# A change to a kernel

A Trainium2 kernel in raw Bass. Each change is traced through the code before it is run; then its result is given, and at the end why.

## The inputs

From the reference program:

~~~python
D_MODEL = 1024
BATCH = 1
SEQ = 512
DEPTH = 2
DEC_BATCH = 8
DEC_SEQ = 4
PAST_LEN = 2048
PAGE_SIZE = 128
HEAD_DIM = 64
N_Q_HEADS = 12
N_KV_HEADS = 4
GQA_GROUP = N_Q_HEADS // N_KV_HEADS
WINDOW = 128
Q_BLOCK = WINDOW
ROPE_THETA = 10000.0
CONV_CH = N_Q_HEADS * HEAD_DIM
CONV_W = 3
N_MEM = 256
N_X_HEADS = 4
X_DIM = N_X_HEADS * HEAD_DIM
D_FF = 4 * D_MODEL
N_MIXERS = 2
N_ATT_LAYERS = (DEPTH + 1) // 2
N_CONV_LAYERS = DEPTH // 2
ATT_IN = N_Q_HEADS * HEAD_DIM + 2 * N_KV_HEADS * HEAD_DIM + X_DIM
CONV_IN = 3 * CONV_CH + X_DIM
MIX_OUT = CONV_CH + X_DIM
EPS = 1e-6
NEG = -1e30
kernel_name = "hybrid_swa_sink_shortconv_memxattn_step"
_drawn_inputs = setup_inputs
def setup_inputs(seed: int = 0) -> dict:
    key = jax.random.key(seed)
    ks = jax.random.split(key, 24)
    f32 = jnp.float32
    def nrm(k, shape, scale=1.0):
        return jax.random.normal(k, shape, f32) * scale
    def gain(k, shape):
        return 1.0 + 0.05 * jax.random.normal(k, shape, f32)
    return {
        "x_prompt": nrm(ks[0], (BATCH, SEQ, D_MODEL)),
        "x_sample": nrm(ks[1], (DEC_BATCH, DEC_SEQ, D_MODEL)),
        "mem_prompt": nrm(ks[2], (BATCH, N_MEM, D_MODEL)),
        "cache_swa_k": nrm(ks[3], (N_ATT_LAYERS, DEC_BATCH, WINDOW, N_KV_HEADS, HEAD_DIM)),
        "cache_swa_v": nrm(ks[4], (N_ATT_LAYERS, DEC_BATCH, WINDOW, N_KV_HEADS, HEAD_DIM)),
        "state_conv": nrm(ks[5], (N_CONV_LAYERS, DEC_BATCH, CONV_W - 1, CONV_CH)),
        "cache_mem_k": nrm(ks[6], (DEPTH, DEC_BATCH, N_MEM, N_X_HEADS, HEAD_DIM)),
        "cache_mem_v": nrm(ks[7], (DEPTH, DEC_BATCH, N_MEM, N_X_HEADS, HEAD_DIM)),
        "norm_mix": gain(ks[8], (DEPTH, D_MODEL)),
        "w_in_att": nrm(ks[9], (N_ATT_LAYERS, D_MODEL, ATT_IN), D_MODEL ** -0.5),
        "q_norm_att": gain(ks[10], (N_ATT_LAYERS, HEAD_DIM)),
        "k_norm_att": gain(ks[11], (N_ATT_LAYERS, HEAD_DIM)),
        "sinks": nrm(ks[12], (N_ATT_LAYERS, N_Q_HEADS), 0.5),
        "w_in_conv": nrm(ks[13], (N_CONV_LAYERS, D_MODEL, CONV_IN), D_MODEL ** -0.5),
        "conv_w": nrm(ks[14], (N_CONV_LAYERS, CONV_W, CONV_CH), CONV_W ** -0.5),
        "norm_mem": gain(ks[15], (DEPTH, D_MODEL)),
        "w_mem_kv": nrm(ks[16], (DEPTH, D_MODEL, 2 * X_DIM), D_MODEL ** -0.5),
        "q_norm_x": gain(ks[17], (DEPTH, HEAD_DIM)),
        "k_norm_x": gain(ks[18], (DEPTH, HEAD_DIM)),
        "w_out": nrm(ks[19], (DEPTH, MIX_OUT, D_MODEL), MIX_OUT ** -0.5),
        "norm_mlp": gain(ks[20], (DEPTH, D_MODEL)),
        "w_up": nrm(ks[21], (DEPTH, D_MODEL, D_FF), D_MODEL ** -0.5),
        "w_down": nrm(ks[22], (DEPTH, D_FF, D_MODEL), D_FF ** -0.5),
    }
def setup_inputs(seed=0):
    import zlib
    import numpy as np
    out = dict(_drawn_inputs(seed))
    spreads = {}
    factors = {'q_norm_att': 5.609, 'sinks': 8.0, 'q_norm_x': 8.0}
    for name, (base, spread) in spreads.items():
        noise = np.random.default_rng([zlib.crc32(name.encode()), seed]).standard_normal(out[name].shape)
        drawn = base * np.exp(spread * noise) if base else spread * noise
        out[name] = __import__('jax').numpy.asarray(drawn.astype(out[name].dtype))
    for name, factor in factors.items():
        out[name] = (out[name] * factor).astype(out[name].dtype)
    return out
~~~

## The kernel

This version passes the check below. Parts that the changes do not touch are left out, as marked.

~~~python
from contextlib import ExitStack
import numpy as np
import concourse.bass as bass
from concourse import mybir
D = 1024
SEQ = 512
SB, ST = 8, 4
NS = SB * ST
NT = SEQ + NS
HALF = NT // 2
KC = D // 128
NMEM = 256
HD = 64
NQH, NKV, NXH = 12, 4, 4
GRP = NQH // NKV
CONVC = NQH * HD // 128
FF = 4 * D
GROUPS = FF // D
WROW = 2 * GRP * ST
QROW = 32
PAST = 2048
EPS = 1e-6
# ... lines 23 to 29 stand in the diff
Q_MLP1 = Q_OUT1 + 2
QUADS = Q_MLP1 + 4 * GROUPS
C_G = 0
C_HG = C_G + 48
# ... lines 34 to 48 stand in the diff
    f32, f32r = mybir.dt.float32, mybir.dt.float32r
    ALU, ACT = mybir.AluOpType, mybir.ActivationFunctionType
    base = [(nc.sbuf_base + 63) // 64 * 64]
    def place(name, shape, dt=f32, at=None):
        size = int(np.prod(shape[1:])) * 4
        where = base[0] if at is None else at
        if at is None:
            base[0] += (size + 31) // 32 * 32
            assert base[0] <= nc.sbuf_usable_end, (name, base[0], nc.sbuf_usable_end)
        return nc.alloc_sbuf_tensor_at(name, shape, dt, offset=where), where
    X, _ = place("x_res", [128, KC, NT])
    act_hl, at_act = [], []
    for i in range(2):
        hi, where = place(f"act{i}_hi", [128, KC, NT], f32r)
        lo, _ = place(f"act{i}_lo", [128, KC, NT], f32r)
        act_hl.append((hi, lo))
        at_act.append(where)
    z0, _ = place("z0", [128, 12, NT], at=at_act[1])
    sm1, _ = place("sm1", [128, 6, 260], at=at_act[1] + 12 * NT * 4)
    z1, _ = place("z1", [128, 2, NT], at=at_act[0])
    at_v = at_act[0] + 2 * NT * 4
    vconv, _ = place("vconv", [128, 2, SEQ + 8], at=at_v)
    at_s = at_v + 2 * (SEQ + 8) * 4
    sconv, _ = place("sconv", [128, CONVC, SB, ST + 2], at=at_s)
    oconv, _ = place("oconv", [128, CONVC, NT], at=at_s + CONVC * SB * (ST + 2) * 4)
    qpad1, _ = place("qpad1", [128, 2, SB, QROW], at=at_s + CONVC * (SB * (ST + 2) + NT) * 4)
    Zs = [z0, z1]
    NORM_TO = [0, 1, 1, 0]
    stage, _ = place("w_stage", [128, 2, KC, DUO])
    w_hi, _ = place("w_hi", [128, 2, KC, DUO], f32r)
# ... lines 79 to 91 stand in the diff
    con, _ = place("con", [128, C_N])
    nsink, _ = place("nsink", [128, 16])
    memk, _ = place("memk", [128, 2, 2, NMEM])
    memv, _ = place("memv", [128, 2, 2, NXH * HD])
    vp, at_vp = place("vp", [128, 4, NKV * HD])
    vn, _ = place("vn", [128, NKV * HD])
    ocross, _ = place("ocross", [128, 2, NT], at=at_vp)
# ... lines 99 to 108 stand in the diff
    with ExitStack() as ctx:
        def sem(name):
            return ctx.enter_context(nc.semaphore(name))
        zps = [ctx.enter_context(nc.psum_tensor(f"zps{i}", [128, 2, 512], f32)) for i in range(2)]
        tps = ctx.enter_context(nc.psum_tensor("tps", [128, 2, 512], f32))
# ... lines 114 to 127 stand in the diff
        v_t, v_out = sem("v_t"), sem("v_out")
        ch = sem("dve_chain")
        u_sq, u_hi, u_lo = sem("u_sq"), sem("u_hi"), sem("u_lo")
        g_s, g_max, g_exp, g_r, g_p, g_pv, g_t, g_pt, g_o, g_ohi, g_olo = (
            sem("g_" + s) for s in ("s", "max", "exp", "r", "p", "pv", "t", "pt", "o", "ohi", "olo"))
        qp_rdy, kt_new = sem("qp_rdy"), sem("kt_new")
        c_o, c_tail, c_read, c_hi, c_lo = (sem("c_" + s) for s in ("o", "tail", "read", "hi", "lo"))
        b_out, kp_out, win_out, vn_out, stored = (sem(s) for s in ("b_out", "kp_out", "win_out", "vn_out", "stored"))
        y_out, st_rdy = sem("y_out"), sem("st_rdy")
        ident = con[:, C_IDENT:C_IDENT + 128]
        head_sum, token_sum = con[:, C_SUM:C_SUM + 32], con[:, C_SUM + 32:C_SUM + 64]
        eps = con[:, C_EPS:C_EPS + 1]
        def gain(norm, k):
            return con[:, C_G + 8 * norm + k:C_G + 8 * norm + k + 1]
# ... lines 142 to 147 left out
        def wide(ap2d, cols):
            return ap2d[:, 0:cols].rearrange("p (h t) -> p h t", h=2)
        def zp(slot, n=HALF):
            return zps[slot][:, :, 0:n]
        def full(eng, q, p):
            eng.wait_ge(z_full[p % 2], q * 2 + (p // 2 + 1))
        def taken(eng, q, p):
            eng.wait_ge(z_free[p % 2], q * 2 + (p // 2 + 1))
# ... lines 156 to 178 stand in the diff
        GR += [("sx", 1, 0)] + [("xp", 1, hf) for hf in range(4)]
        NGR = len(GR)
        def pairs(j):
            return {"swa": 3, "ss": 2, "sx": 1, "xp": 2}[GR[j][0]]
# ... lines 183 to 204 left out
        J_SX = [GR.index(("sx", l, 0)) for l in range(2)]
# ... lines 206 to 212 left out
        for j, (kind, a, b) in enumerate(GR):
# ... lines 214 to 227 left out
        XCOL = 512 - 16 * SB
# ... lines 229 to 261 left out
        def slot(j):
            return j % 3 if j < G_L1 else j % 2 * 2
        L1 = range(G_L1, len(GR))
        EARLY = 3
        block = ctx.enter_context(nc.Block())
        @block.sync
# ... lines 268 to 275 stand in the diff
                        sp.wait_ge(w_los[d], q)
                        sp.dma_start(stage[:, d].rearrange("p k n -> p (k n)"),
                                     wst.rearrange("a p k n -> (a p) (k n)")[bass.ds(q * 256 + d * 128, 128), :]
# ... lines 279 to 285 stand in the diff
            sp.wait_ge(ld["vb"], 16)
            sp.dma_start(o_vs.rearrange("b s d -> s b d"), vb[ST:128, :, :]).then_inc(win_out, 16)
            sp.wait_ge(r_out, 2)
            sp.dma_start(o_kp, z0[:, 0:2, SEQ - 128:SEQ]).then_inc(kp_out, 16)
            sp.wait_ge(kt_new, 2)
            sp.dma_start(o_ks, kt[:, :, :, ST:132]).then_inc(win_out, 16)
            sp.wait_ge(v_out, 6)
            sp.dma_start(o_vn, vn[0:NS, :]).then_inc(vn_out, 16)
            sp.dma_start(o_vp, vp[:, 3, :]).then_inc(vn_out, 16)
            weights(Q_OUT0 + 1, QUADS)
        @block.tensor
        def _(pe):
            tfree, ofree = [None], [None]
# ... lines 299 to 312 stand in the diff
                    if ready is not None:
                        pe.wait_ge(*ready(j))
                    for i, (w_, r_) in enumerate(((w_hi, hi), (w_hi, lo), (w_lo, hi))):
                        for h in range(parts):
                            mm = pe.matmul(zps[slot][:, h, 0:n], w_[:, d, k, w:w + 128],
                                           r_[:, k, c0 + h * n:c0 + (h + 1) * n],
                                           start=(j == 0 and i == 0), stop=(j == KC - 1 and i == 2))
                    if j == KC - 1:
# ... lines 321 to 330 stand in the diff
                for i in range(2):
                    for half in range(2):
                        r = slice(64 * half, 64 * half + 64)
                        mm = pe.matmul(tps[:, half, i * w:(i + 1) * w], con[r, C_SEL + 128 * i:C_SEL + 128 * (i + 1)],
# ... lines 335 to 341 stand in the diff
                pe.wait_ge(s_inv, n)
                spread_quarters(cols).then_inc(s_spread, 1)
                tfree[0] = (s_rstd, n)
            def headsum(n):
                pe.wait_ge(n_sq, n + 1)
                take(tfree)
                quarter_sums(head_sum, tmp[:, n % 2, :], norm_cols(n)).then_inc(n_ms, 1)
            def headspread(n):
# ... lines 350 to 352 left out
            def midway(*calls):
                def between(j, mm):
                    if j == KC // 2 - 1:
                        for f, args in calls:
                            f(*args)
# ... lines 358 to 371 stand in the diff
                pe.transpose(ops[0:NS, 1, 0:128], z0[:, 10 + c, SEQ:NT], ident).then_inc(v_t, 1)
                ofree[0] = (v_out, 5 + c)
            def score_pair(j, p):
# ... lines 375 to 508 left out
            def mlp_group(q, l, u0, first=None, stat=None):
                for m in range(8):
                    panel(q + m // 4, m % 4, *act_hl[1 - l], ready=first if m == 0 else None,
                          between=midway((colspread, (stat, NT))) if m == 1 and stat else None)
# ... lines 513 to 516 left out
            def mlp(q0, l, first, stat):
                mlp_group(q0, l, 32 * l, first, stat)
                with pe.Fori(1, GROUPS) as g:
# ... lines 520 to 550 stand in the diff
            mlp(Q_MLP0, 0, normed(1), 3)
            def chunk_read(k, mm):
                if k < EARLY:
                    mm.then_inc(c_read, 1)
            def between_sx(k, _mm):
                mm = values_sx(1, (k,), (0, 1))
                if k == SB - 1:
                    mm.then_inc(g_o, 1)
# ... lines 559 to 579 left out
        def _(dve):
            chained = [0]
            def link(ins):
                chained[0] += 1
                ins.then_inc(ch, 1)
                dve.wait_ge(ch, chained[0])
            def split_lo(q, d):
                dve.wait_ge(w_his[d], q + 1)
                dve.tensor_tensor(w_lo[:, d], stage[:, d], w_hi[:, d].bitcast(f32), ALU.subtract).then_inc(w_los[d], 1)
            def split_next(q, p):
                if p % 2 == 0 and next_duo(q, p):
                    split_lo(*next_duo(q, p))
            def take_scaled(q, p, out, cols=NT):
                full(dve, q, p)
# ... lines 594 to 607 stand in the diff
                dve.wait_ge(n_sd, n + 1)
                dve.reciprocal(tmp[:, 3, 0:cols // 4], tmp[:, 2, 0:cols // 4]).then_inc(n_inv, 1)
            def head_norm(n):
                kind, l, i = NORMS[n]
                cols = norm_cols(n)
                dve.wait_ge(n_spread, n + 1)
                taken(dve, *norm_panel(n))
                src = norm_src(n)
                dst = memk[:, l, i, :] if kind == "mem" else src
                dve.scalar_tensor_tensor(out=wide(dst, cols), in0=wide(src, cols), scalar=hgain(norm_gain(n)),
                                         in1=tps[:, :, 0:cols // 2], op0=ALU.mult, op1=ALU.mult).then_inc(n_out, 1)
            def turned_memv(n):
                l, c = n // 2, n % 2
                dve.wait_ge(v_t, n + 1)
                dve.tensor_copy(memv[:, l, :, c * 128:(c + 1) * 128], ops[:, :, 0:128]).then_inc(v_out, 1)
            def norm_lo(n, k, norm):
                dve.wait_ge(a_his, 8 * n + k + 1)
                hi, lo = act_hl[NORM_TO[n]]
                dve.scalar_tensor_tensor(out=lo[:, k, :], in0=X[:, k, :], scalar=gain(norm, k),
                                         in1=hi[:, k, :].bitcast(f32), op0=ALU.mult, op1=ALU.subtract).then_inc(a_los, 1)
# ... lines 628 to 697 left out
            def mlp_group(q, l, u0, first=False, stat=None, then=None):
# ... lines 699 to 711 left out
                for m in range(8):
                    split_next(q + (2 + m // 4), m % 4)
                    residual(q + 2, m)
                    if then:
                        taken(dve, q + 2 + m // 4, m % 4)
                        norm_lo(then[0], m, then[1])
            def mlp(q0, l, stat, then):
                mlp_group(q0, l, 32 * l, first=l == 0, stat=stat)
# ... lines 720 to 776 stand in the diff
            mlp(Q_MLP0, 0, 3, (2, 1))
            def mixer_lo(n):
                c = O1_ORDER[n]
                dve.wait_ge(c_hi, n + 1)
                src = oconv[:, c, :] if c < 6 else ocross[:, c - 6, :]
                dve.tensor_tensor(act_hl[1][1][:, c, :], src, act_hl[1][0][:, c, :].bitcast(f32), ALU.subtract).then_inc(c_lo, 1)
# ... lines 783 to 836 left out
        def _(act):
            sd_free = [None]
            def copy(out, in_, **kw):
                return act.activation(out, in_, ACT.Copy, **kw)
            def split_hi(q, d, first=False):
                act.wait_ge(w_in[d], q * 16 + 16)
                if not first:
                    act.wait_ge(z_full[1], q * 2 + (d - 1))
                copy(w_hi[:, d], stage[:, d]).then_inc(w_his[d], 1)
            def split_next(q, p):
                if p % 2 == 0 and next_duo(q, p):
                    split_hi(*next_duo(q, p), first=isinstance(q, int) and next_duo(q, p)[0] == 0)
# ... lines 849 to 854 left out
            def root_tokens(n, cols):
                w = cols // 4
                root(tps[:, 0, 0:w], tmp[:, 2, 0:w], D, s_full, n, s_sd, (s_inv, n))
            def root_heads(n):
                w = norm_cols(n) // 4
                root(tps[:, 0, 0:w], tmp[:, 2, 0:w], HD, n_ms, n + 1, n_sd, (n_inv, n + 1))
            def square(n):
                taken(act, *norm_panel(n))
                if n >= 2:
                    act.wait_ge(n_ms, n - 1)
                act.activation(tmp[:, n % 2, 0:norm_cols(n)], norm_src(n), ACT.Square).then_inc(n_sq, 1)
            def norm_hi(n, k, norm):
                copy(act_hl[NORM_TO[n]][0][:, k, :], X[:, k, :], scale=gain(norm, k)).then_inc(a_his, 1)
# ... lines 868 to 919 left out
            def mlp_group(q, l, u0, first=False, stat=None, then=None, last=False):
# ... lines 921 to 930 left out
                for m in range(8):
# ... lines 932 to 935 left out
                    if last:
                        taken(act, q + 2 + m // 4, m % 4)
                        act.dma_start(yT[:, m, :], X[:, m, :]).then_inc(y_out, 16)
            def mlp(q0, l, stat, then, last):
                mlp_group(q0, l, 32 * l, first=l == 0, stat=stat)
                with act.Fori(1, GROUPS - 1) as g:
# ... lines 942 to 1005 stand in the diff
            out_proj(Q_OUT0, 1, 2)
            mlp(Q_MLP0, 0, 3, (2, 1), False)
            def mixer_hi(n):
# ... lines 1009 to 1013 left out
                copy(act_hl[1][0][:, c, :], oconv[:, c, :] if c < 6 else ocross[:, c - 6, :]).then_inc(c_hi, 1)
# ... lines 1015 to 1044 left out
        def _(pool):
            n_chain = [0]
            def link(ins):
                n_chain[0] += 1
# ... lines 1049 to 1056 stand in the diff
                    if k == 0:
                        link(pool.tensor_tensor(pacc[:, 0:cols], x, x, ALU.mult))
                        continue
                    link(pool.tensor_tensor(psq[:, 0:cols], x, x, ALU.mult))
                    ins = pool.tensor_tensor(pacc[:, 0:cols], pacc[:, 0:cols], psq[:, 0:cols], ALU.add)
# ... lines 1062 to 1068 stand in the diff
                    ins = pool.tensor_copy(dst[r, h // 2, :, h * 4:h * 4 + 4],
                                           src(h // 2)[r, SEQ:NT].rearrange("p (b t) -> p b t", b=SB))
                ins.then_inc(qp_rdy, 1)
            def scale(j):
                kind, a, b = GR[j]
                at, w = slot(j), width(j)
                pool.wait_ge(g_r, j + 1)
                for u in range(2 * pairs(j)):
                    if scaled_by(j, u) == "dve":
                        continue
                    ins = pool.tensor_scalar(sm[at][:, u, 0:w], sm[at][:, u, 0:w], st[:, at, 2, u:u + 1], None, ALU.mult)
                    if kind != "ss":
                        ins.then_inc(g_p, 1)
                if kind == "ss":
                    link(ins)
                    for u in range(2 * pairs(j)):
                        own = sm[at][:, u, 128:132].unsqueeze(1).broadcast_to([128, SB, ST])
# ... lines 1086 to 1107 stand in the diff
            for r in range(8):
                pool.wait_ge(r_sw[r % 2], 64 * (r // 2 + 1))
                z, other = z0[:, r, :], tmp[:, 4 + r % 2, :]
                pool.tensor_tensor(z, z, cs[:, 0, :], ALU.mult)
# ... lines 1112 to 1117 stand in the diff
            pool.wait_ge(n_out, N_QX[0] + 2)
            pool.memset(qs[:, :, :, :], 0.0)
            link(pool.memset(qpad0[:, :, :, :], 0.0))
            for c in range(6):
                for hf in range(2):
                    r, at = slice(64 * hf, 64 * hf + 64), (hf * GRP + c % GRP) * ST
                    ins = pool.tensor_copy(qs[r, c // GRP, :, at:at + ST],
                                           z0[r, 2 + c, SEQ:NT].rearrange("p (b t) -> p b t", b=SB))
            ins.then_inc(qp_rdy, 1)
# ... lines 1127 to 1163 left out
def kernel(**inputs):
# ... lines 1165 to 1168 left out
        return w.reshape(KC, 128, -1, DUO).transpose(2, 1, 0, 3)
    def feat(a):
        return a.reshape(-1, KC, 128).transpose(2, 1, 0)
    order = [(2 * hp + hf) * GRP + g for hp in range(2) for g in range(GRP) for hf in range(2)]
# ... lines 1173 to 1180 stand in the diff
            parts.append(x["w_up"][l][:, g * D:(g + 1) * D])
            parts.append(x["w_down"][l][g * D:(g + 1) * D])
    mlp(0)
    wc = x["w_in_conv"][0]
    cc = CONVC * 128
    cols = [wc[:, 3 * cc:]]
# ... lines 1187 to 1190 left out
    wst = np.concatenate([duos(p) for p in parts], axis=0)
    assert wst.shape[0] == 2 * QUADS
    con = np.zeros((128, C_N), np.float32)
# ... lines 1194 to 1215 left out
    for half in range(2):
# ... lines 1217 to 1219 left out
    half = HD // 2
# ... lines 1221 to 1224 left out
    rope = np.stack([np.tile(cos, (4, 1)), np.concatenate([-sin, sin, -sin, sin])], axis=1).astype(np.float32)
# ... lines 1226 to 1257 left out
    cs = r["o_cs"].transpose(2, 3, 1, 0).reshape(1, SB, 2, cc)
    return tuple(np.ascontiguousarray(a) for a in
                 (y[:SEQ].reshape(1, SEQ, D), y[SEQ:].reshape(SB, ST, D), kp, vp, cp, mk, mv, ks, vs, cs))
~~~

## The check

Each version is built for the chip and then run in the instruction-level simulator with its race detector on. The run must end, and the outputs must be finite and agree with the reference within bounds. A version can fail by a data race, a semaphore race, a deadlock, NaN or inf, wrong values, a read of memory that it has not written, or a refusal by the build. The simulator fills memory that was never written with NaN and refuses most reads of bytes that still belong to an earlier tile.

## Change 1, to the kernel above

~~~diff
--- before.py
+++ after.py
@@ -23,7 +23,7 @@
 NEG = -1e30
 SCALE = HD ** -0.5
 DUO = 256
-Q_MEM, Q_ATT, Q_OUT0 = 0, 2, 5
+Q_MEM, Q_ATT, Q_OUT0 = (0, 2), (1, 3, 4), 5
 Q_MLP0 = 7
 Q_CONV = Q_MLP0 + 4 * GROUPS
 Q_OUT1 = Q_CONV + 5
@@ -34,15 +34,15 @@
 C_CW = C_HG + 6
 C_SINK = C_CW + 18
 C_SROW = C_SINK + 12
-C_IDENT = C_SROW + 4
-C_SEL = C_IDENT + 128
-C_SUM = C_SEL + 256
-C_MASKP = C_SUM + 64
+C_EPS = C_SROW + 4
+C_SUM = C_EPS + 1
+C_SEL = C_SUM + 64
+C_IDENT = C_SEL + 256
+C_MASKP = C_IDENT + 128
 C_MASKS = C_MASKP + 256
 C_BLK = C_MASKS + 132
 C_ST = C_BLK + 2 * SB
-C_EPS = C_ST + 96
-C_ZERO = C_EPS + 1
+C_ZERO = C_ST + 96
 C_N = C_ZERO + 1
 def build_kernel(nc, xT, memT, wst, cst, rope, swakT, swav, xkT, xv, yT, o_kp, o_vp, o_cp, o_mk, o_mv,
                  o_ks, o_vs, o_vn, o_cs):
@@ -79,13 +79,15 @@
     w_lo, _ = place("w_lo", [128, 2, KC, DUO], f32r)
     rstd, at_rstd = place("rstd", [128, NT])
     ptx, _ = place("ptx", [128, 2, 256], at=at_rstd)
+    mem_rstd, _ = place("mem_rstd", [128, NMEM])
     psq, at_psq = place("psq", [128, NT])
     pacc, _ = place("pacc", [128, NT])
-    msq, _ = place("msq", [128, KC, NMEM])
+    mem1_lo, _ = place("mem1_lo", [128, KC, NMEM], f32r)
     sm0, _ = place("sm0", [128, 6, 260], at=at_psq)
     sm2, _ = place("sm2", [128, 6, 260], at=at_psq + 6 * 260 * 4)
     sm = [sm0, sm1, sm2]
     tmp, at_tmp = place("tmp", [128, 6, NT])
+    msq, _ = place("msq", [128, KC, NMEM], at=at_tmp)
     qs, _ = place("qs", [128, 2, SB, QROW], at=at_tmp)
     qpad0, _ = place("qpad0", [128, 2, SB, QROW], at=at_tmp + 2 * SB * QROW * 4)
     pts, _ = place("pts", [128, 2, 4 * 128], at=at_tmp + 4 * SB * QROW * 4)
@@ -99,10 +101,12 @@
     kt, at_kt = place("kt", [128, 2, SB, 132])
     memx, _ = place("memx", [128, KC, NMEM], at=at_kt)
     vb, at_vb = place("vb", [128, SB, NKV * HD])
+    mem1_hi, _ = place("mem1_hi", [128, KC, NMEM], f32r, at=at_vb)
     kxs = [place(f"kx{i}", [128, 2, 4, NMEM], at=w)[0] for i, w in enumerate((at_kt, at_vb))]
     vxs = [place(f"vx{i}", [128, 2, 4, NXH * HD], at=w)[0] for i, w in enumerate((at_kt, at_vb))]
     pt, at_pt = place("pt", [128, 2, 2, 768])
     cs, _ = place("cs", [128, 2, NT], at=at_pt)
+    mem_z, _ = place("mem_z", [128, 4, NMEM], at=at_pt + 2 * NT * 4)
     st, _ = place("st", [128, 3, 3, 6])
     tails, _ = place("tails", [128, CONVC, 2])
     stails, _ = place("stails", [128, CONVC, SB, 2])
@@ -114,14 +118,16 @@
         ops = ctx.enter_context(nc.psum_tensor("ops", [128, 2, 512], f32))
         w_in = [sem(f"w_in{d}") for d in range(2)]
         w_his = [sem(f"w_his{d}") for d in range(2)]
-        w_his_half, w_los_half = sem("w_his_half"), sem("w_los_half")
+        w_hi_first, w_lo_first = sem("w_hi_first"), sem("w_lo_first")
         w_los = [sem(f"w_los{d}") for d in range(2)]
         z_full = [sem(f"z_full{s}") for s in range(2)]
         z_free = [sem(f"z_free{s}") for s in range(2)]
-        ld = {n: sem("ld_" + n) for n in ("con", "con2", "mem0", "mem1", "x", "rope", "kt", "vb", "kx0", "kx1", "vx0", "vx1")}
-        m_hi, m_full, m_los = sem("m_hi"), sem("m_full"), [sem(f"m_lo{l}") for l in range(2)]
+        ld = {n: sem("ld_" + n) for n in ("con", "con2", "mem0", "mem1", "w0", "x0", "x1", "x2", "x3", "rope", "kt", "vb", "kx0", "kx1", "vx0", "vx1")}
+        warm = sem("warm")
+        m_sq, m_hi, m_los = sem("m_sq"), sem("m_hi"), [sem(f"m_lo{l}") for l in range(2)]
         a_his, a_los = sem("a_his"), sem("a_los")
         sq_acc, pool_ch = sem("sq_acc"), sem("pool_chain")
+        x_sq, x_sum = sem("x_sq"), sem("x_sum")
         s_full, s_sd, s_inv, s_spread, s_rstd = (sem("s_" + s) for s in ("full", "sd", "inv", "spread", "rstd"))
         n_sq, n_ms, n_sd, n_inv, n_spread, n_out = (sem("n_" + s) for s in ("sq", "ms", "sd", "inv", "spread", "out"))
         r_sw, r_out = [sem(f"r_sw{i}") for i in range(2)], sem("r_out")
@@ -156,23 +162,26 @@
         def next_duo(q, p):
             nq, nd = (q, 1) if p == 0 else (q + 1, 0)
             return None if isinstance(nq, int) and nq >= QUADS else (nq, nd)
-        NORMS = [("mem", l, c) for l in range(2) for c in range(2)]
-        N_ATT = len(NORMS)
-        NORMS += [("att", 0, i) for i in range(8)]
-        N_QX = [len(NORMS), len(NORMS) + 2]
-        NORMS += [("qx", 0, 8), ("qx", 0, 9), ("qx", 1, 0), ("qx", 1, 1)]
+        FRONT = [(kind, l, 4 * b + p) for kind, l, b in (("mem", 0, 0), ("att", 0, 0), ("mem", 1, 0), ("att", 0, 1), ("att", 0, 2))
+                 for p in range(4)]
+        NORMED = [f for f in FRONT if f[2] < (2 if f[0] == "mem" else 10)]
+        NORMS = [(("qx" if f[0] == "att" and f[2] >= 8 else f[0]),) + f[1:] for f in NORMED] + [("qx", 1, 0), ("qx", 1, 1)]
+        N_QX = [NORMS.index(("qx", 0, 8)), NORMS.index(("qx", 1, 0))]
+        def front_norm(s):
+            return NORMED.index(FRONT[s]) if 0 <= s < len(FRONT) and FRONT[s] in NORMED else None
         def norm_cols(n):
             return NMEM if NORMS[n][0] == "mem" else NT
         def norm_src(n):
             kind, l, i = NORMS[n]
-            return tmp[:, 4, i * 256:(i + 1) * 256] if kind == "mem" else Zs[l][:, i, :]
+            return mem_z[:, i, :] if kind == "mem" else Zs[l][:, i, :]
         def norm_gain(n):
             kind, l, i = NORMS[n]
             return 4 + l if kind == "mem" else (2 + l if kind == "qx" else (1 if i < 2 else 0))
         def norm_panel(n):
             kind, l, i = NORMS[n]
-            q0 = {"mem": l, "att": Q_ATT, "qx": Q_ATT if l == 0 else Q_CONV}[kind]
-            return q0 + i // 4, i % 4
+            if kind == "mem":
+                return Q_MEM[l], i
+            return (Q_ATT[i // 4] if l == 0 else Q_CONV + i // 4), i % 4
         GR = [("swa", 0, 0), ("swa", 0, 1), ("ss", 0, 0)] + [("swa", blk, hp) for blk in (1, 2) for hp in range(2)]
         GR += [("sx", 0, 0), ("swa", 3, 0), ("swa", 3, 1)] + [("xp", 0, hf) for hf in range(4)]
         G_L1 = len(GR)
@@ -268,8 +277,9 @@
         def _(sp):
             for i in range(2):
                 sp.dma_start(memx[:, 4 * i:4 * i + 4, :], memT[:, 4 * i:4 * i + 4, :]).then_inc(ld[f"mem{i}"], 16)
-            for d in range(2):
-                sp.dma_start(stage[:, d], wst[d]).then_inc(w_in[d], 16)
+            sp.dma_start(stage[:, 0, 0:4, :], wst[0, :, 0:4, :]).then_inc(ld["w0"], 16)
+            sp.dma_start(stage[:, 0, 4:8, :], wst[0, :, 4:8, :]).then_inc(w_in[0], 16)
+            sp.dma_start(stage[:, 1], wst[1]).then_inc(w_in[1], 16)
             def weights(q0, q1):
                 with sp.Fori(q0, q1) as q:
                     for d in range(2):
@@ -279,7 +289,7 @@
                                      ).then_inc(w_in[d], 16)
             weights(1, Q_OUT0 + 1)
             for l in range(2):
-                sp.wait_ge(n_out, 4)
+                sp.wait_ge(n_out, NORMS.index(("mem", 1, 1)) + 1)
                 sp.dma_start(o_mk[l].rearrange("(c f) d n -> (f d) c n", f=2), memk[:, l, :, :]).then_inc(stored, 16)
                 sp.wait_ge(v_out, 4)
                 sp.dma_start(o_mv[l], memv[:, l, :, :]).then_inc(stored, 16)
@@ -299,14 +309,11 @@
             def take(cell):
                 if cell[0] is not None:
                     pe.wait_ge(*cell[0])
-            def panel(q, p, hi, lo, c0=0, c1=NT, ready=None, guard=True, order=range(KC), between=None):
+            def panel(q, p, hi, lo, c0=0, c1=NT, ready=None, order=range(KC), between=None):
                 d, slot, w = p // 2, p % 2, (p % 2) * 128
-                if not guard and p == 0:
-                    pe.wait_ge(w_los_half, 1)
-                elif p % 2 == 0 or not guard:
+                if p % 2 == 0:
                     pe.wait_ge(w_los[d], q + 1)
-                if guard:
-                    pe.wait_ge(z_free[slot], q * 2 + p // 2)
+                pe.wait_ge(z_free[slot], q * 2 + p // 2)
                 parts = 2 if c1 - c0 > 512 else 1
                 n = (c1 - c0) // parts
                 for j, k in enumerate(order):
@@ -321,10 +328,10 @@
                         mm.then_inc(z_full[slot], 1)
                     if between is not None:
                         between(j, mm)
-            def quarter_sums(kind, src, cols):
+            def quarter_sums(kind, src, cols, first=True, last=True):
                 w = cols // 4
                 for j in range(4):
-                    mm = pe.matmul(tps[32 * j:32 * j + 32, 0, 0:w], kind, src[:, j * w:(j + 1) * w], start=True, stop=True)
+                    mm = pe.matmul(tps[32 * j:32 * j + 32, 0, 0:w], kind, src[:, j * w:(j + 1) * w], start=first, stop=last)
                 return mm
             def spread_quarters(cols):
                 w = cols // 4
@@ -335,7 +342,7 @@
                                        tmp[r, 3, 0:w], start=True, stop=True)
                 return mm
             def colsum(n, cols):
-                pe.wait_ge(sq_acc, n)
+                pe.wait_ge(sq_acc, n - 2)
                 take(tfree)
                 quarter_sums(token_sum, pacc, cols).then_inc(s_full, 1)
             def colspread(n, cols):
@@ -358,14 +365,14 @@
                 return between
             def turn_memv(n):
                 l, c = n // 2, n % 2
-                taken(pe, Q_MEM + l, 2 + c)
+                taken(pe, Q_MEM[l], 2 + c)
                 take(ofree)
                 for t in range(2):
-                    mm = pe.transpose(ops[:, t, 0:128], tmp[:, 5, c * 256 + t * 128:c * 256 + (t + 1) * 128], ident)
+                    mm = pe.transpose(ops[:, t, 0:128], mem_z[:, 2 + c, t * 128:(t + 1) * 128], ident)
                 mm.then_inc(v_t, 1)
                 ofree[0] = (v_out, n + 1)
             def turn_v(c):
-                taken(pe, Q_ATT + 2, 2 + c)
+                taken(pe, Q_ATT[2], 2 + c)
                 take(ofree)
                 for t in range(4):
                     pe.transpose(ops[:, 0, t * 128:(t + 1) * 128], z0[:, 10 + c, t * 128:(t + 1) * 128], ident)
@@ -520,31 +527,57 @@
                     mlp_group(g * 4 + q0, l, g * 8 + 32 * l)
             def normed(n):
                 return lambda k: (a_los, 8 * n + k + 1)
-            pe.wait_ge(ld["con2"], 16)
-            colsum(1, NMEM)
-            for l in range(2):
-                for p in range(4):
-                    mid = [(colspread, (1, NMEM))] if (l, p) == (0, 0) else [(headspread, (2 * l + p - 2,))] if p >= 2 else []
-                    panel(Q_MEM + l, p, *act_hl[1], l * NMEM, (l + 1) * NMEM,
-                          ready=(lambda k: (m_los[l], k + 1)) if p == 0 else None, guard=l > 0 or p >= 2, between=midway(*mid))
-                    if p in (1, 2):
-                        headsum(2 * l + p - 1)
-                    if p == 3:
-                        turn_memv(2 * l)
-                    if (l, p) == (1, 0):
-                        turn_memv(1)
-            for i in range(12):
-                mid = [(colspread, (2, NT))] if i == 1 else [(headspread, (N_ATT + i - 2,))] if i >= 2 else []
-                panel(Q_ATT + i // 4, i % 4, *act_hl[0], ready=normed(0) if i == 0 else None, between=midway(*mid))
-                if i == 0:
-                    turn_memv(3)
-                    colsum(2, NT)
-                if 1 <= i <= 10:
-                    headsum(N_ATT + i - 1)
-                if i == 10:
+            def first_panels():
+                for k in range(KC):
+                    pe.wait_ge(m_los[0], k + 1)
+                    if k < KC - 1:
+                        pe.wait_ge(w_lo_first, k + 1)
+                    else:
+                        pe.wait_ge(w_los[0], 1)
+                    for p in range(2):
+                        for i, (w_, r_) in enumerate(((w_hi, act_hl[1][0]), (w_hi, act_hl[1][1]), (w_lo, act_hl[1][0]))):
+                            mm = pe.matmul(zps[p][:, 0, 0:NMEM], w_[:, 0, k, p * 128:(p + 1) * 128], r_[:, k, 0:NMEM],
+                                           start=(k == 0 and i == 0), stop=(k == KC - 1 and i == 2))
+                        if k == KC - 1:
+                            mm.then_inc(z_full[p], 1)
+                    if k == 5:
+                        pe.wait_ge(ld["con"], 16)
+                        pe.wait_ge(m_sq, 2)
+                        for c in range(KC):
+                            mm = quarter_sums(token_sum, msq[:, c, :], NMEM, c == 0, c == KC - 1)
+                        mm.then_inc(s_full, 1)
+            def token_squares(k, _mm):
+                if k == 0:
+                    take(tfree)
+                pe.wait_ge(x_sq, k + 1)
+                mm = quarter_sums(token_sum, (psq, pacc)[k % 2], NT, k == 0, k == KC - 1)
+                mm.then_inc(x_sum, 1)
+                if k == KC - 1:
+                    pe.nop().then_inc(s_full, 1)
+            first_panels()
+            colspread(1, NMEM)
+            headsum(front_norm(0))
+            for s in range(2, len(FRONT)):
+                kind, l, i = FRONT[s]
+                q, p = s // 4, s % 4
+                mid = [(colspread, (2, NT))] if s == 5 else []
+                if front_norm(s - 2) is not None:
+                    mid.append((headspread, (front_norm(s - 2),)))
+                if kind == "mem":
+                    hi, lo = (act_hl[1], (mem1_hi, mem1_lo))[l]
+                    panel(q, p, hi, lo, 0, NMEM, ready=(lambda k: (m_los[1], k + 1)) if (l, p) == (1, 0) else None, between=midway(*mid))
+                else:
+                    panel(q, p, *act_hl[0], ready=normed(0) if i == 0 else None, between=token_squares if i == 0 else midway(*mid))
+                if front_norm(s - 1) is not None:
+                    headsum(front_norm(s - 1))
+                if s == 3:
+                    pe.wait_ge(ld["con2"], 16)
+                if FRONT[s - 1][0] == "mem" and FRONT[s - 1][2] >= 2:
+                    turn_memv(2 * FRONT[s - 1][1] + FRONT[s - 1][2] - 2)
+                if (kind, i) == ("att", 10):
                     for p in range(pairs(0)):
                         score_pair(0, p)
-                if i == 11:
+                if (kind, i) == ("att", 11):
                     turn_v(0)
             attention_0()
             out_proj(Q_OUT0, 0, lambda k: (g_olo, O0_READY[k]), range(KC))
@@ -594,14 +627,14 @@
                 if cols > 512:
                     ins = dve.tensor_tensor(halves(out), zp(p % 2), halves(rstd[:, :]), ALU.mult)
                 else:
-                    ins = dve.tensor_tensor(out, zps[p % 2][:, 0, 0:cols], rstd[:, 0:cols], ALU.mult)
+                    ins = dve.tensor_tensor(out, zps[p % 2][:, 0, 0:cols], mem_rstd[:, 0:cols], ALU.mult)
                 ins.then_inc(z_free[p % 2], 1)
             def token_inverse(n, cols):
                 dve.wait_ge(s_sd, n)
                 dve.reciprocal(tmp[:, 3, 0:cols // 4], tmp[:, 2, 0:cols // 4]).then_inc(s_inv, 1)
             def token_rstd(n, cols):
                 dve.wait_ge(s_spread, n)
-                dve.tensor_copy(wide(rstd, cols), tps[:, :, 0:cols // 2]).then_inc(s_rstd, 1)
+                dve.tensor_copy(wide(rstd if cols == NT else mem_rstd, cols), tps[:, :, 0:cols // 2]).then_inc(s_rstd, 1)
                 dve.wait_ge(s_rstd, n)
             def head_inverse(n):
                 cols = norm_cols(n)
@@ -720,57 +753,80 @@
                 with dve.Fori(1, GROUPS - 1) as g:
                     mlp_group(g * 4 + q0, l, g * 8 + 32 * l)
                 mlp_group(q0 + 4 * (GROUPS - 1), l, 32 * l + 8 * (GROUPS - 1), then=then)
-            def memory_lo(k):
-                l, cols = 0, slice(0, NMEM)
-                dve.wait_ge(m_hi, k + 1)
-                dve.scalar_tensor_tensor(out=act_hl[1][1][:, k, cols], in0=memx[:, k, :], scalar=gain(4 + l, k),
-                                         in1=act_hl[1][0][:, k, cols].bitcast(f32), op0=ALU.mult,
+            def memory_lo(l, k):
+                hi, lo = ((act_hl[1][0][:, k, 0:NMEM], act_hl[1][1][:, k, 0:NMEM]), (mem1_hi[:, k, :], mem1_lo[:, k, :]))[l]
+                dve.wait_ge(m_hi, 8 * l + k + 1)
+                dve.scalar_tensor_tensor(out=lo, in0=memx[:, k, :], scalar=gain(4 + l, k), in1=hi.bitcast(f32), op0=ALU.mult,
                                          op1=ALU.subtract).then_inc(m_los[l], 1)
+            def memory_square(i):
+                dve.wait_ge(ld[f"mem{i}"], 16)
+                m = memx[:, 4 * i:4 * i + 4, :]
+                dve.tensor_tensor(msq[:, 4 * i:4 * i + 4, :], m, m, ALU.mult).then_inc(m_sq, 1)
+            def first_lo(k):
+                if k < KC - 1:
+                    dve.wait_ge(w_hi_first, k + 1)
+                else:
+                    dve.wait_ge(w_his[0], 1)
+                dve.tensor_tensor(w_lo[:, 0, k, :], stage[:, 0, k, :], w_hi[:, 0, k, :].bitcast(f32), ALU.subtract).then_inc(
+                    w_lo_first if k < KC - 1 else w_los[0], 1)
+            dve.memset(st[:, 0, 0, 0:1], 1.0).then_inc(warm, 1)
+            memory_square(0)
             dve.wait_ge(ld["con"], 16)
-            dve.wait_ge(ld["mem0"], 16)
             for k in range(KC):
-                memory_lo(k)
-            for half, made, done in ((0, w_his_half, w_los_half), (1, w_his[0], w_los[0])):
-                dve.wait_ge(made, 1)
-                c = slice(half * 128, half * 128 + 128)
-                dve.tensor_tensor(w_lo[:, 0, :, c], stage[:, 0, :, c], w_hi[:, 0, :, c].bitcast(f32), ALU.subtract).then_inc(done, 1)
-            link(dve.tensor_scalar(nsink[:, :], con[:, C_SINK:C_SINK + 16], -1.0, None, ALU.mult))
+                if k == 4:
+                    memory_square(1)
+                memory_lo(0, k)
+                first_lo(k)
             token_inverse(1, NMEM)
+            token_rstd(1, NMEM)
+            for p in range(2):
+                take_scaled(0, p, mem_z[:, p, :], NMEM)
             split_lo(0, 1)
-            token_rstd(1, NMEM)
-            for l in range(2):
-                for p in range(4):
-                    q = Q_MEM + l
-                    if (l, p) != (0, 0):
-                        split_next(q, p)
-                    take_scaled(q, p, tmp[:, 4 + p // 2, (p % 2) * 256:(p % 2) * 256 + 256], NMEM)
-                    if p in (1, 2):
-                        head_inverse(2 * l + p - 1)
-                    norm_lo(0, 4 * l + p, 0)
-                    if p in (1, 2):
-                        head_norm(2 * l + p - 1)
-                    if p == 3:
-                        turned_memv(2 * l)
-                    if (l, p) == (1, 0):
-                        turned_memv(1)
+            head_inverse(0)
+            for k in range(2):
+                norm_lo(0, k, 0)
+            split_lo(1, 0)
+            head_norm(0)
+            take_scaled(0, 2, mem_z[:, 2, :], NMEM)
+            head_inverse(1)
+            for k in range(2, 4):
+                norm_lo(0, k, 0)
+            take_scaled(0, 3, mem_z[:, 3, :], NMEM)
+            head_norm(1)
+            for k in range(4, KC):
+                norm_lo(0, k, 0)
+            dve.tensor_scalar(nsink[:, :], con[:, C_SINK:C_SINK + 16], -1.0, None, ALU.mult).then_inc(warm, 1)
             dve.wait_ge(ld["rope"], 16)
             dve.wait_ge(ld["con2"], 16)
-            for i in range(12):
-                q, p = Q_ATT + i // 4, i % 4
-                if i == 0:
-                    turned_memv(3)
+            dve.wait_ge(warm, 2)
+            for s in range(4, len(FRONT)):
+                kind, l, i = FRONT[s]
+                q, p = s // 4, s % 4
+                if s == 4:
+                    turned_memv(0)
                     token_inverse(2, NT)
+                    split_next(q, p)
                     token_rstd(2, NT)
-                take_scaled(q, p, z0[:, i, :])
-                if 1 <= i <= 10:
-                    head_inverse(N_ATT + i - 1)
-                if i < 10:
+                if kind == "mem":
+                    take_scaled(q, p, mem_z[:, i, :], NMEM)
+                else:
+                    take_scaled(q, p, z0[:, i, :])
+                if s == 5:
+                    turned_memv(1)
+                if front_norm(s - 1) is not None:
+                    head_inverse(front_norm(s - 1))
+                if s > 4 and (kind, i) != ("att", 10):
                     split_next(q, p)
-                if i == 10:
+                if (kind, i) == ("att", 10):
                     for p in range(pairs(0)):
                         max_pair(0, p)
-                if 1 <= i <= 10:
-                    head_norm(N_ATT + i - 1)
+                if s in (5, 6, 7):
+                    for k in range((0, 3, 6)[s - 5], (3, 6, 8)[s - 5]):
+                        memory_lo(1, k)
+                if front_norm(s - 1) is not None:
+                    head_norm(front_norm(s - 1))
+                if FRONT[s - 1][0:2] == ("mem", 1) and FRONT[s - 1][2] >= 2:
+                    turned_memv(2 + FRONT[s - 1][2] - 2)
             attention_0()
             dve.wait_ge(kp_out, 16)
             out_proj(Q_OUT0, 1, 2)
@@ -942,64 +998,69 @@
                     mlp_group(g * 4 + q0, l, g * 8 + 32 * l)
                 mlp_group(q0 + 4 * (GROUPS - 1), l, 32 * l + 8 * (GROUPS - 1), then=then, last=last)
             def memory_hi(l, k):
-                copy(act_hl[1][0][:, k, l * NMEM:(l + 1) * NMEM], memx[:, k, :], scale=gain(4 + l, k)).then_inc(m_hi, 1)
+                hi = act_hl[1][0][:, k, 0:NMEM] if l == 0 else mem1_hi[:, k, :]
+                copy(hi, memx[:, k, :], scale=gain(4 + l, k)).then_inc(m_hi, 1)
             act.dma_start(con[:, 0:C_IDENT], cst[:, 0:C_IDENT]).then_inc(ld["con"], 16)
+            act.wait_ge(warm, 1)
+            act.activation(st[:, 0, 0, 1:2], st[:, 0, 0, 0:1], ACT.Sqrt)
             def swapped(r):
-                act.wait_ge(n_out, N_ATT + r + 1)
+                act.wait_ge(n_out, NORMS.index(("att", 0, r)) + 1)
                 if r >= 2:
                     act.wait_ge(r_out, r - 1)
                 for to in range(0, 128, 32):
                     act.dma_start(tmp[to:to + 32, 4 + r % 2, :], z0[to ^ 32:(to ^ 32) + 32, r, :]).then_inc(r_sw[r % 2], 16)
-            def memory_full(k):
-                act.wait_ge(sq_acc, 1)
-                copy(msq[:, k, :], memx[:, k, :], scale=gain(5, k)).then_inc(m_full, 1)
+            def first_hi(k):
+                copy(w_hi[:, 0, k, :], stage[:, 0, k, :]).then_inc(w_hi_first if k < KC - 1 else w_his[0], 1)
+            def normed_x(k):
+                if k % 2 == 0:
+                    act.wait_ge(ld[f"x{k // 2}"], 16)
+                norm_hi(0, k, 0)
+                if k >= 2:
+                    act.wait_ge(x_sum, k - 1)
+                act.activation((psq, pacc)[k % 2][:, :], X[:, k, :], ACT.Square).then_inc(x_sq, 1)
             act.wait_ge(ld["con"], 16)
-            act.wait_ge(ld["mem0"], 16)
-            for k in range(4):
+            for k in range(KC):
+                if k % 4 == 0:
+                    act.wait_ge(ld[f"mem{k // 4}"], 16)
                 memory_hi(0, k)
-            act.wait_ge(ld["mem1"], 16)
-            act.dma_start(con[:, C_IDENT:C_N], cst[:, C_IDENT:C_N]).then_inc(ld["con2"], 16)
-            act.dma_start(X[:, :, :], xT).then_inc(ld["x"], 16)
-            act.dma_start(cs[:, :, :], rope).then_inc(ld["rope"], 16)
-            for k in range(4, KC):
-                memory_hi(0, k)
-            act.wait_ge(w_in[0], 16)
-            copy(w_hi[:, 0, :, 0:128], stage[:, 0, :, 0:128]).then_inc(w_his_half, 1)
-            copy(w_hi[:, 0, :, 128:DUO], stage[:, 0, :, 128:DUO]).then_inc(w_his[0], 1)
-            memory_hi(1, 0)
-            memory_hi(1, 1)
+                if k == 0:
+                    act.wait_ge(ld["w0"], 16)
+                if k == 4:
+                    act.wait_ge(w_in[0], 16)
+                    for j in range(4):
+                        act.dma_start(X[:, 2 * j:2 * j + 2, :], xT[:, 2 * j:2 * j + 2, :]).then_inc(ld[f"x{j}"], 16)
+                    act.dma_start(con[:, C_IDENT:C_N], cst[:, C_IDENT:C_N]).then_inc(ld["con2"], 16)
+                    act.dma_start(cs[:, :, :], rope).then_inc(ld["rope"], 16)
+                first_hi(k)
+            root_tokens(1, NMEM)
             split_hi(0, 1, first=True)
-            act.wait_ge(ld["con2"], 16)
-            memory_full(0)
-            root_tokens(1, NMEM)
-            memory_full(1)
+            square(0)
+            square(1)
+            root_heads(0)
+            for k in range(2):
+                normed_x(k)
+            split_hi(1, 0)
+            root_heads(1)
             for k in range(2, KC):
-                memory_hi(1, k)
-                memory_full(k)
-            act.wait_ge(ld["x"], 16)
-            for l in range(2):
-                for p in range(4):
-                    if (l, p) != (0, 0):
-                        split_next(Q_MEM + l, p)
-                    norm_hi(0, 4 * l + p, 0)
-                    if p < 2:
-                        square(2 * l + p)
-                    if p in (1, 2):
-                        root_heads(2 * l + p - 1)
-            for i in range(12):
-                split_next(Q_ATT + i // 4, i % 4)
-                if i == 0:
+                normed_x(k)
+            for s in range(4, len(FRONT)):
+                kind, l, i = FRONT[s]
+                split_next(s // 4, s % 4)
+                if s == 4:
                     root_tokens(2, NT)
-                if i < 10:
-                    square(N_ATT + i)
-                if 1 <= i <= 10:
-                    root_heads(N_ATT + i - 1)
-                if 2 <= i <= 9:
-                    swapped(i - 2)
-                if i == 10:
+                if front_norm(s) is not None:
+                    square(front_norm(s))
+                if front_norm(s - 1) is not None:
+                    root_heads(front_norm(s - 1))
+                if s in (5, 6, 7):
+                    for k in range((0, 3, 6)[s - 5], (3, 6, 8)[s - 5]):
+                        memory_hi(1, k)
+                if FRONT[s - 2][0] == "att" and FRONT[s - 2][2] < 8:
+                    swapped(FRONT[s - 2][2])
+                if (kind, i) == ("att", 10):
                     for p in range(pairs(0)):
                         exp_pair(0, p)
-                if i == 11:
+                if (kind, i) == ("att", 11):
                     turned_v(0)
             attention_0()
             act.wait_ge(kp_out, 16)
@@ -1049,8 +1110,7 @@
                 ins.then_inc(pool_ch, 1)
                 pool.wait_ge(pool_ch, n_chain[0])
             def sum_squares(n, src, cols, before):
-                if n > 1:
-                    pool.wait_ge(s_full, n - 1)
+                pool.wait_ge(s_full, n - 1)
                 for k in range(KC):
                     before(k)
                     x = src[:, k, 0:cols]
@@ -1062,7 +1122,7 @@
                     if k < KC - 1:
                         link(ins)
                 ins.then_inc(sq_acc, 1)
-                pool.wait_ge(sq_acc, n)
+                pool.wait_ge(sq_acc, n - 2)
             def spread_queries(src, dst):
                 for h in range(4):
                     r = slice(64 * (h % 2), 64 * (h % 2) + 64)
@@ -1086,22 +1146,7 @@
                         blk = con[:, C_BLK + u % 2 * SB:C_BLK + (u % 2 + 1) * SB].unsqueeze(2).broadcast_to([128, SB, ST])
                         pool.tensor_tensor(sm[at][:, u, 160:192].rearrange("p (b t) -> p b t", b=SB), own, blk,
                                            ALU.mult).then_inc(g_p, 1)
-            for i in range(2):
-                pool.wait_ge(ld[f"mem{i}"], 16)
-                m = memx[:, 4 * i:4 * i + 4, :]
-                link(pool.tensor_tensor(msq[:, 4 * i:4 * i + 4, :], m, m, ALU.mult))
-            for n in (4, 2):
-                link(pool.tensor_tensor(msq[:, 0:n, :], msq[:, 0:n, :], msq[:, n:2 * n, :], ALU.add))
-            pool.tensor_tensor(pacc[:, 0:NMEM], msq[:, 0, :], msq[:, 1, :], ALU.add).then_inc(sq_acc, 1)
-            for k in range(KC):
-                pool.wait_ge(m_full, k + 1)
-                pool.tensor_tensor(act_hl[1][1][:, k, NMEM:2 * NMEM], msq[:, k, :],
-                                   act_hl[1][0][:, k, NMEM:2 * NMEM].bitcast(f32), ALU.subtract).then_inc(m_los[1], 1)
-            pool.wait_ge(ld["x"], 16)
-            sum_squares(2, X, NT, lambda k: None)
-            pool.dma_start(vb[:, :, :], swav).then_inc(ld["vb"], 16)
-            for l in range(2):
-                pool.wait_ge(m_los[l], KC)
+            pool.wait_ge(m_los[1], KC)
             pool.wait_ge(m_hi, 16)
             pool.dma_start(kt[:, :, :, 0:128], swakT).then_inc(ld["kt"], 16)
             pool.wait_ge(ld["rope"], 16)
@@ -1112,6 +1157,8 @@
                 link(pool.tensor_tensor(other, other, cs[:, 1, :], ALU.mult))
                 pool.tensor_tensor(z, z, other, ALU.add).then_inc(r_out, 1)
             pool.wait_ge(r_out, 8)
+            full(pool, Q_MEM[1], 3)
+            pool.dma_start(vb[:, :, :], swav).then_inc(ld["vb"], 16)
             pool.wait_ge(ld["kt"], 16)
             for hp in range(2):
                 pool.tensor_copy(kt[:, hp, :, 128:132], z0[:, hp, SEQ:NT].rearrange("p (b t) -> p b t", b=SB)).then_inc(kt_new, 1)
@@ -1173,8 +1220,8 @@
     qcols = np.concatenate([np.arange(h * HD, (h + 1) * HD) for h in order])
     c0, c1, c2 = NQH * HD, (NQH + NKV) * HD, (NQH + 2 * NKV) * HD
     wa = x["w_in_att"][0]
-    parts = [x["w_mem_kv"][0], x["w_mem_kv"][1],
-             np.concatenate([wa[:, c0:c1], wa[:, qcols], wa[:, c2:], wa[:, c1:c2]], axis=1),
+    watt = np.concatenate([wa[:, c0:c1], wa[:, qcols], wa[:, c2:], wa[:, c1:c2]], axis=1)
+    parts = [x["w_mem_kv"][0], watt[:, 0:4 * 128], x["w_mem_kv"][1], watt[:, 4 * 128:],
              np.concatenate([x["w_out"][0][qcols], x["w_out"][0][c0:]], axis=0)]
     def mlp(l):
         for g in range(GROUPS):
~~~

### Trace

1. The hunks in order:
   - Quad numbers become `Q_MEM=(0,2)` and `Q_ATT=(1,3,4)`. Constant columns are reordered.
   - New buffers are `mem_rstd`, `mem1_lo`, `mem1_hi` (at `vb`) and `mem_z` (in `pt`). `msq` moves onto `tmp`.
   - New semaphores are `warm`, `m_sq`, `x_sq`, `x_sum`, `w_hi_first`, `w_lo_first`, `ld x0..x3` and `ld w0`.
   - `FRONT`/`NORMED` rebuild `NORMS`.
   - SP splits the first weight load. The `o_mk` wait becomes index 7.
   - PE gets `first_panels`, `token_squares` and a new loop over `FRONT`, and `quarter_sums` can accumulate.
   - DVE gets `memory_square`, `first_lo` and a reordered prologue.
   - ACT gets `first_hi`, `normed_x` and a Sqrt warm-up.
   - Pool loses its sum of squares, its `sq_acc` counts drop by 2, and the `vb` load moves later.
   - The host reorders the weight parts.

2. Indices. `FRONT` has 20 entries: s 0-3 mem0, 4-7 att 0-3, 8-11 mem1, 12-19 att 4-11. `s // 4` gives quads 0, 1, 2, 3, 4, matching `Q_MEM`, `Q_ATT` and the host's `parts` at 512 columns per quad. `NORMS` is mem0 (0,1), att 0-3 (2-5), mem1 (6,7), att 4-7 (8-11), qx (12,13), qx of layer 1 (14,15). `N_QX` stays [12, 14]. The o_mk wait is 8, which covers both layers. These agree.

3. Constants. EPS=88, SUM=89, SEL=153, IDENT=409, MASKP=537, MASKS=793, BLK=925, ST=941, ZERO=1037, C_N=1038. The first DMA covers 0:409, so eps, sums and SEL arrive with `ld["con"]`. PE waits on it at k == 5 and on con2 before the first transpose.

4. Space, in bytes. X and the act pairs take 87040, the weights 49152, `rstd` 2176, `mem_rstd` 1024, `psq` and `pacc` 4352, `mem1_lo` 8192 and `tmp` 13056, which makes 164992. `con` 4160, `nsink` 64, `memk`/`memv`/`vp` 12288 and `vn` 1024 bring 182528. `kt` 8448, `vb` 8192, `pt` 12288, `st` 224, `tails` 64 and `stails` 384 bring 212128. The SBUF page of the Trainium skill puts about 208 KiB (212992) as usable, so 864 bytes remain for the unseen `nc.sbuf_base`. It fits unless that base is large; a small risk stays.

5. Does `msq` over `tmp` collide? It spans 8192 bytes, rows 0-3. PE reads it at k == 5, then `s_full` reaches 1. ACT writes `tmp[:, 2]` only after `s_full` 1, and the squares follow on ACT. `mem1_hi` is 8192 bytes at `vb`, and the `vb` load waits on `full(pool, 2, 3)`, z_full[1] >= 6, the last mem1 panel. Both places close.

6. Prologue counts. PE's `first_panels` needs `m_los[0]` k+1 and `w_lo_first` k+1 (or `w_los[0]` 1), which DVE gives one per trip from ACT's `memory_hi` and `first_hi`. At k == 5 `m_sq` 2 is needed; DVE does `memory_square(1)` at k == 4. PE then runs `colspread(1)` (s_inv 1 from DVE) and `headsum(0)` (n_sq 1 from ACT `square(0)`, which needs z_free[0] 1 from `take_scaled(0, 0)`). All are reachable.

7. PE at s=2: `panel(0, 2)` needs w_los[1] 1, given by `split_lo(0, 1)`. Its middle runs `headspread(0)`, and afterwards `headsum(1)` takes n_out 1. DVE does `head_inverse(0)`, `norm_lo` 0 and 1 (a_his 2, from `normed_x(0)` and `normed_x(1)`, neither of which waits on x_sum), `split_lo(1, 0)` and `head_norm(0)`. So n_out = 1. `take_scaled(0, 2)` makes z_free[0] = 2. ACT's `root_heads(1)` makes n_sd 2, and DVE's `head_inverse(1)` makes n_inv 2.

8. Next on DVE: `for k in range(2, 4): norm_lo(0, k, 0)`. The k=3 call waits `a_his >= 4`. Who gives the fourth? ACT in `normed_x(3)`. ACT first has to finish `normed_x(2)`: `norm_hi` makes a_his 3, then `act.wait_ge(x_sum, k - 1)`, which is x_sum >= 1. So a_his 4 requires x_sum 1.

9. Who gives x_sum 1? Only PE's `token_squares(0)` at s=4. PE passes s=3: `panel(0, 3)` has z_free[1] 1, `headspread(1)` has n_inv 2, and `turn_memv(0)` has z_free[0] 2. At s=4 `panel(1, 0)` has w_los[0] 2, z_free[0] 2 and a_los 1. The k=0 matmuls issue, then `if k == 0: take(tfree)` runs before the sums.

10. What does `tfree` hold there? The last user of `tps` is `headspread(1)`; its three body lines are left out. The printed twin `colspread` sets `tfree[0] = (s_rstd, n)`, the DVE increment after `tps` has been read. For a head norm the `tps` reader is `head_norm`, whose increment is `n_out`, so the matching value is (n_out, 2). Neither `turn_memv` nor the s=3 panel changes `tfree`; `turn_memv` touches only `ofree`.

11. Who gives n_out 2? DVE's `head_norm(1)`, written after `norm_lo(0, 3, 0)` and after `take_scaled(0, 3, ...)`. DVE is stuck at a_his 4. The ring is DVE (a_his 4) on ACT (x_sum 1) on PE (n_out 2) on DVE. Does any other line raise a_his, x_sum or n_out by then? The printed increments are `norm_hi`, `token_squares` and `head_norm` only. The two spare buffers `(psq, pacc)[k % 2]` let ACT run ahead just for k = 0 and 1, so the ring closes on every schedule.

12. Other places. `pe.nop().then_inc(s_full, 1)` follows the last square sum. The PSUM page of the Trainium skill says a nop's increment is no completion signal for the matmul ahead of it, and ACT's `root_tokens(2)` reads `tps` on it. That is a possible data race, but it sits at k=7 of s=4, after the ring's point. `warm` reaches 1 and then 2 from DVE alone, and ACT waits only for 1, so it is sound. `mem_z` (4352 to 8448 inside `pt`) lies clear of `cs`.

13. Weighing. The stop at a_his 4 / x_sum 1 / n_out 2 comes first and does not depend on timing; only the unseen `tfree` value of `headspread` leaves doubt. If it were absent, `tps` would be overwritten unordered. The nop race comes later, and the space margin is a lesser risk. The forecast is that the run hangs early in the front section, with DVE, ACT and PE waiting on one another.

Verdict before the run: it deadlocks (chance of passing: 5 in 100).

### Result

The version deadlocked.

~~~text
DeadlockException: Deadlock detected!
simulate(): machine quiescent with 18 timeline(s) still parked — deadlock:
  core 0 I-10146: parked on SemWait { wait: SyncWait { sync_type: semaphore, id: 107, ant_name: Some("w_los1"), wait_mode: sem_ge_reg, wait_value: None, wait_reg: Some("SP_SP_weights_fori_106_i_snap_109") }, receive_overhead_ns: 0 }
  core 0 I-361: parked on SemWait { wait: SyncWait { sync_type: semaphore, id: 149, ant_name: Some("n_out"), wait_mode: sem_ge_imm, wait_value: Some(2), wait_reg: None }, receive_overhead_ns: 12 }
  core 0 I-7242: parked on SemWait { wait: SyncWait { sync_type: semaphore, id: 133, ant_name: Some("a_his"), wait_mode: sem_ge_imm, wait_value: Some(4), wait_reg: None }, receive_overhead_ns: 7 }
  core 0 I-8680: parked on SemWait { wait: SyncWait { sync_type: semaphore, id: 138, ant_name: Some("x_sum"), wait_mode: sem_ge_imm, wait_value: Some(1), wait_reg: None }, receive_overhead_ns: 8 }
[cut]
~~~

## Trying a fix

Steps 8 to 11 found this ring: `a_his` 4, `x_sum` 1 and `n_out` 2 in the cut message are its three waits. `norm_lo(0, 3, 0)` must follow `head_norm(1)`. The `nop` increment of step 12 is mended too: the last square sum gives `s_full` itself.

~~~diff
--- before.py
+++ after.py
@@ -552,7 +552,5 @@
                 pe.wait_ge(x_sq, k + 1)
                 mm = quarter_sums(token_sum, (psq, pacc)[k % 2], NT, k == 0, k == KC - 1)
-                mm.then_inc(x_sum, 1)
-                if k == KC - 1:
-                    pe.nop().then_inc(s_full, 1)
+                mm.then_inc(x_sum if k < KC - 1 else s_full, 1)
             first_panels()
             colspread(1, NMEM)
@@ -790,9 +788,8 @@
             take_scaled(0, 2, mem_z[:, 2, :], NMEM)
             head_inverse(1)
-            for k in range(2, 4):
-                norm_lo(0, k, 0)
+            norm_lo(0, 2, 0)
             take_scaled(0, 3, mem_z[:, 3, :], NMEM)
             head_norm(1)
-            for k in range(4, KC):
+            for k in range(3, KC):
                 norm_lo(0, k, 0)
             dve.tensor_scalar(nsink[:, :], con[:, C_SINK:C_SINK + 16], -1.0, None, ALU.mult).then_inc(warm, 1)
~~~

`norm_lo(0, 2, 0)` needs only `a_his` 3, which ACT gives before its `x_sum` wait. `head_norm(1)` then gives `n_out` 2, PE sums the first squares, and `a_his` 4 follows. `x_sum` now ends at 7, while its largest wait is 6. The matmul's own increment orders the `tps` read. A later fault in left-out attention code, such as a race over the moved buffers, remains possible, but the printed counts of the front section close. Chance of passing: 77 in 100.

The patched version passed the check.

The run confirms that the front section now finishes and the outputs agree; the patched version was not run on a chip. The patch cures the ring. It gives up only the early place of `norm_lo(0, 3, 0)` on DVE. "`norm_lo(0, 3, 0)` must follow `head_norm(1)`" is too strong: ACT could also give `norm_hi(0, 3, 0)` ahead of the `x_sum` wait in `normed_x(2)`. The `s_full` hunk was never run alone, so the run does not show whether the check would have refused the nop's increment.

## Why change 1 failed

The deciding rule is that a wait on an in-order queue holds every later line of that queue, so an increment written behind the wait cannot help to release it. Before the change Pool summed the squares of `X`, and the printed `norm_hi(0, ...)` calls had no wait on those sums between them.

A chip would hang too (not run): the hang page of the Trainium skill names an unsatisfiable set of semaphore waits as a cause.

The trace in hindsight. The forecast was right, and steps 8 to 11 decided it. Step 10 inferred the `tfree` value of `headspread` from left-out lines; the message's `n_out` wait value 2 supports it. The build ran to simulation, so the space doubt of step 4 is settled as well. Step 12's doubt, the nop increment of `s_full`, was not reached by the failing run. The patched version does not have that nop: `mm.then_inc(x_sum if k < KC - 1 else s_full, 1)` signals from the matmul.

To carry over. When work is reordered over several engines that reuse buffers, run each in-order queue up to the first reuse of a buffer and check that the release, including the wait on shared PSUM, does not depend, directly or through other queues, on a later line of the queue that is waiting.
